# A change to a kernel

A Trainium2 kernel in raw Bass. Each change is traced through the code before it is run; then its result is given, and at the end why.

## The inputs

From the reference program:

~~~python
D_MODEL = 1024
BATCH = 1
SEQ = 1024
DEPTH = 1
MEM_LEN = 256
NORM_EPS = 1e-6
MLA_HEADS = 8
MLA_NOPE_DIM = 64
MLA_ROPE_DIM = 32
MLA_QK_DIM = MLA_NOPE_DIM + MLA_ROPE_DIM
MLA_V_DIM = 64
MLA_Q_RANK = 192
MLA_KV_RANK = 128
ROPE_BASE = 10000.0
Q_BLOCK = 128
HG_HEADS = 4
HG_KEY_DIM = 128
HG_VAL_DIM = 128
HG_CHUNK = 64
MLA_WIDTH = MLA_HEADS * MLA_V_DIM
HG_FWIDTH = HG_HEADS * HG_KEY_DIM
HG_WIDTH = HG_HEADS * HG_VAL_DIM
MIX_WIDTH = MLA_WIDTH + HG_WIDTH
IN_SIZES = (MLA_Q_RANK, MLA_KV_RANK, MLA_ROPE_DIM, HG_FWIDTH, HG_FWIDTH, HG_FWIDTH, HG_WIDTH, HG_WIDTH)
IN_WIDTH = sum(IN_SIZES)
X_HEADS = 4
X_HEAD_DIM = D_MODEL // X_HEADS
MOE_GROUPS = 8
MOE_PER_GROUP = 8
MOE_EXPERTS = MOE_GROUPS * MOE_PER_GROUP
MOE_TOP_K = 2
MOE_HIDDEN = 256
MOE_BLOCK = 128
_first_inputs = first_inputs
SSM_GROUP = 16
SSM_WIDTH = D_MODEL // 2
SSM_GROUPS = SSM_WIDTH // SSM_GROUP
SSM_STATE = 64
CONV_WIDTH = D_MODEL
CONV_K = 3
D_FF = 4 * D_MODEL
DT_MIN = 1e-3
DT_MAX = 1e-1
def setup_inputs(seed=0):
    out = dict(first_inputs(seed))
    for name, value in second_inputs(seed + 1).items():
        if name != "x":
            out[name + "_2"] = value
    return out
def setup_inputs(seed=0):
    import zlib
    import numpy as np
    out = dict(_drawn_inputs(seed))
    spreads = {}
    factors = {'norm_ffn': 8.0,
     'moe_w_group': 3.831,
     'moe_b_group': 8.0,
     'moe_w_expert': 4.103,
     'moe_b_expert': 8.0,
     'moe_w_gate': 3.809,
     'moe_w_up': 3.583,
     'moe_w_down': 3.585,
     'norm_mix_g_2': 59.373,
     'b_in_2': 59.419,
     'lam_re_2': 64.0,
     'lam_im_2': 64.0,
     'log_dt_2': 64.0,
     'ssm_b_re_2': 64.0,
     'ssm_b_im_2': 64.0,
     'ssm_c_re_2': 64.0,
     'ssm_c_im_2': 64.0,
     'ssm_d_2': 200.0,
     'w_glu_a_2': 3.276,
     'w_glu_b_2': 23.905,
     'conv_b_2': 200.0,
     'norm_mlp_g_2': 200.0,
     'norm_final_g_2': 22.885}
    for name, (base, spread) in spreads.items():
        noise = np.random.default_rng([zlib.crc32(name.encode()), seed]).standard_normal(out[name].shape)
        drawn = base * np.exp(spread * noise) if base else spread * noise
        out[name] = jnp.asarray(drawn.astype(out[name].dtype))
    for name, factor in factors.items():
        out[name] = (out[name] * factor).astype(out[name].dtype)
    return out
~~~

## The kernel

This version passes the check below. Parts that the changes do not touch are left out, as marked.

~~~python
import math
from contextlib import ExitStack
import numpy as np
import concourse.bass as bass
from concourse import mybir
P = 128
F32 = mybir.dt.float32
F32R = mybir.dt.float32r
BF16 = mybir.dt.bfloat16
I32 = mybir.dt.int32
ALU = mybir.AluOpType
ACT = mybir.ActivationFunctionType
AX = mybir.AxisListType.X
T = 1024
NT = T // P
D = 1024
KD = D // P
EPS = 1e-6
CH = 512
# ... lines 20 to 22 left out
HALF = ROPE // 2
# ... lines 24 to 27 left out
MEM = 256
XH, XD = 4, 256
G, PG, E, EH = 8, 8, 64, 256
# ... lines 31 to 33 left out
NBLK = PAIRED + OVB
# ... lines 35 to 46 left out
    def __init__(self, eng, sem, tally):
        self.eng, self.sem, self.tally = eng, sem, tally
# ... lines 49 to 54 left out
        self.nc, self.ctx, self.n, self.live, self.spent, self.held = nc, ctx, 0, [], [], []
# ... lines 56 to 60 left out
    def chain(self, name, eng):
        sem, tally = self.own[name]
        return Chain(eng, sem, tally)
    def sem(self, name):
        self.n += 1
        self.live.append(self.nc.alloc_semaphore(f"{name}_{self.n}"))
        return self.live[-1]
    def hold_sem(self, name):
        self.held.append(self.nc.alloc_semaphore(name))
        return self.held[-1]
# ... lines 71 to 73 left out
    def recycle(self, most=60):
        if len(self.live) > most:
            self.spent += self.live
            self.live = []
# ... lines 78 to 84 left out
    def keep_busy(self, bank, n):
        for _ in range(n):
            self.nc.tensor.matmul(bank[:, 0:P], self.ident[:], self.ones[:], start=True, stop=True)
def sbuf(ctx, nc, name, shape, dt=F32):
    return ctx.enter_context(nc.sbuf_tensor(name, shape, dt))
def twins(ctx, nc, name, other, shape):
    tensor = sbuf(ctx, nc, name, shape)
    return tensor, nc.alloc_sbuf_tensor_at(other, shape, F32, offset=nc.sbuf_base - 4 * math.prod(shape[1:]))
# ... lines 93 to 96 left out
    rows = a["x"][0].rearrange("(m p) d -> p m d", p=P)
# ... lines 98 to 131 left out
def norm_transpose(c, name, src, dst, gain, tiles, keep=None):
# ... lines 133 to 135 left out
        junk = sbuf(ctx, nc, f"{name}_junk", [P, D])
        ssq = sbuf(ctx, nc, f"{name}_ssq", [P, tiles])
        rstd = sbuf(ctx, nc, f"{name}_rstd", [P, tiles])
        normed = sbuf(ctx, nc, f"{name}_normed", [P, 2, D])
        ps = psum(ctx, nc, f"{name}_ps", 4)
        squared, scale_ready, row_ready, turned, evacuated = [
            c.sem(f"{name}_{x}") for x in ("squared", "scale_ready", "row_ready", "turned", "evacuated")]
        kept = [c.sem(f"{name}_kept{b}") for b in range(2)]
# ... lines 144 to 189 left out
def norm_split(c, name, src, dst, gain, tiles, room=None, loads=(), arrived=None, fetch=None,
               gain_in=None, ahead=None, first=None, stream=None, following=None, sums_of=None):
# ... lines 192 to 195 left out
    tiles = len(blocks)
    rows = lambda n: blocks[n][0][:, blocks[n][1]]
    part = lambda n, i: blocks[n][2][i][:, :, blocks[n][1] * P:(blocks[n][1] + 1) * P]
    with ExitStack() as ctx:
        ssq = sbuf(ctx, nc, f"{name}_ssq", [P, tiles])
        rstd = sbuf(ctx, nc, f"{name}_rstd", [P, tiles])
        if room is None:
            room = sbuf(ctx, nc, f"{name}_room", [P, 3 * D])[:]
        junk, normed = room[:, 2 * D:3 * D], room[:, 0:2 * D].rearrange("p (b d) -> p b d", b=2)
        ps = psum(ctx, nc, f"{name}_ps", 8)
        summed, rooted, inverted, row_ready, turned, high_ready, evacuated = [c.sem(f"{name}_{x}") for x in (
            "summed", "rooted", "inverted", "row_ready", "turned", "high_ready", "evacuated")]
# ... lines 208 to 211 left out
        sums = lambda m: ps[:, 2 * (m % 4):2 * (m % 4) + 2, :].rearrange("p b (k t) -> p (b k) t", t=P)
# ... lines 213 to 313 left out
    def __init__(self, w, rows, src, evacuate, engine, tokens=None, then=None, finish=None, after=0,
                 ready=None, tiles=None, places=None):
        self.tiles, self.places = tiles, places
        self.w, self.rows, self.evacuate, self.engine, self.then = w, rows, evacuate, engine, then
        self.src, self.nk, self.finish, self.after, self.ready = src, w.shape[1], finish, after, ready
        self.tokens = tokens or (lambda b: slice(b * P, (b + 1) * P))
class Stream:
    def __init__(self, c, ctx, name, kp=2, cuts=2, at=None):
# ... lines 322 to 332 left out
    def begin(self, sp, jobs):
        for s, (_, _, w) in enumerate(self.pieces(jobs)[:2]):
            self.load(sp, s, w)
        self.started = 2
# ... lines 337 to 339 left out
        raw, (high, _) = self.first_pieces(self.pieces(jobs)[0][2])
# ... lines 341 to 343 left out
        raw, (high, low) = self.first_pieces(self.pieces(jobs)[0][2])
        dve.wait_ge(ready, 1)
        self.c.nc.vector.tensor_tensor(low.bitcast(F32R), raw, high, ALU.subtract).then_inc(done, 1)
def project(c, name, stream, jobs, banks=8, source=None, source_at=0, side=None, following=None, fetch=None, tail=None,
            busy=(0, 0)):
# ... lines 349 to 351 left out
    n, started, before, precut = len(pieces), stream.started, list(c.arrivals), stream.precut
    tiles = [list(j.tiles or range(banks)) for j in jobs]
    places = [list(j.places or range(banks)) for j in jobs]
    multiplied = [sum(len(tiles[i]) for i, _, _ in pieces[:s]) for s in range(n + 1)]
    stream.started = stream.precut = 0
# ... lines 357 to 360 left out
        ps = psum(ctx, nc, f"{name}_ps", banks if side and side.banks else 8)
# ... lines 362 to 367 left out
        high_ready, low_ready, products = [c.sem(f"{name}_{x}") for x in ("high_ready", "low_ready", "products")]
        next_high, next_low = c.sem(f"{name}_next_high"), c.sem(f"{name}_next_low")
        emptied = {e: c.sem(f"{name}_{e}_emptied") for e in ("scalar", "vector")}
# ... lines 371 to 380 left out
        def part(s, which):
            return stream.cut[:, s % cuts, which, :, :pieces[s][2].shape[-1]]
# ... lines 383 to 524 left out
        ps = psum(ctx, nc, f"{name}_ps", 8)
        turned, high_ready, emptied = [c.sem(f"{name}_{x}") for x in ("turned", "high_ready", "emptied")]
        sums = lambda n: ps[:, n % 8].rearrange("p (k t) -> p k t", t=P)
# ... lines 528 to 551 left out
        ps = psum(ctx, nc, f"{name}_ps", 8)
        turned = c.sem(f"{name}_turned")
        out = [c.sem(f"{name}_out{e}") for e in range(2)]
        def run(eng, copy, parity):
            for n in range(parity, len(items), 2):
                eng.wait_ge(turned, n + 1)
                evacuate(n, ps[:, n % 8], copy).then_inc(out[parity], 1)
# ... lines 559 to 588 left out
        bias = sbuf(ctx, nc, f"{name}_bias", [P, n])
        total = sbuf(ctx, nc, f"{name}_total", [P, n])
        inv = sbuf(ctx, nc, f"{name}_inv", [P, n])
        scored, bias_ready, probs_ready, turned, mixed, stored = [
            c.sem(f"{name}_{x}") for x in
            ("scored", "bias_ready", "probs_ready", "turned", "mixed", "stored")]
        copied = [c.sem(f"{name}_copied{s}") for s in range(nsb)]
# ... lines 596 to 695 left out
        top, bias, total, inv = [sbuf(ctx, nc, f"{name}_{x}", [P, n]) for x in ("top", "bias", "total", "inv")]
        scored, bias_ready, probs_ready, scaled, turned, mixed, stored = [
            c.sem(f"{name}_{x}") for x in
            ("scored", "bias_ready", "probs_ready", "scaled", "turned", "mixed", "stored")]
        copied = [c.sem(f"{name}_copied{s}") for s in range(nsb)]
# ... lines 701 to 707 left out
        def due(x):
            p, e = divmod(x, 4)
            heads = [0] if x < 0 else [1] if x == 0 else [2 * p + 2] if e == 1 else [2 * p + 3] if e == 3 else []
            return x + 1 if x + 1 < n // per else None, [h for h in heads if h < MH]
# ... lines 712 to 835 left out
    meaned, rooted = c.sem(f"{name}_meaned"), c.sem(f"{name}_rooted")
# ... lines 837 to 851 left out
def wide_norm(c, name, x, junk, ssq, width, gain, store=None):
    nc = c.nc
    c.recycle()
    tiles, groups = x.shape[1], x.shape[2]
    rooted, scaled = c.sem(f"{name}_rooted"), c.sem(f"{name}_scaled")
# ... lines 857 to 887 left out
    for part in (PI_A, PI_B, PI_C):
# ... lines 889 to 892 left out
    do = c.chain("gpsimd", pool)
# ... lines 894 to 900 left out
        do(nc.gpsimd.affine_select(out=blocks(now), in_=blocks(c.ones[:]), compare_op=ALU.is_ge, fill=0.0,
                                   base=0, pattern=[[-w, P // w], [0, w]], channel_multiplier=1))
        do(nc.gpsimd.affine_select(out=blocks(now), in_=blocks(now), compare_op=ALU.is_ge, fill=0.0,
                                   base=w - 1, pattern=[[w, P // w], [0, w]], channel_multiplier=-1))
# ... lines 905 to 916 left out
        whole, mine = lies("hg_whole", [P, 2, 2, T // 2], 48), lies("hg_mine", [P, 2, T], 56)
# ... lines 918 to 920 left out
        ps = psum(ctx, nc, "hg_ps", 8)
# ... lines 922 to 925 left out
        merged, turned, copied, update, stepped, summed, evacuated = [per_slot(n) for n in (
            "merged", "turned", "copied", "update", "stepped", "summed", "evacuated")]
# ... lines 928 to 1124 left out
    def vector(self, dve, s):
        pass
    def scalar(self, act, s):
        pass
# ... lines 1129 to 1134 left out
    def gpsimd(self, pool):
        pass
# ... lines 1137 to 1145 left out
    def sums(self, m):
        ps, b = (self.tail_ps, 2 * m) if m < NT // 2 else (self.ps, 4 + 2 * (m % 2))
        return ps[:, b:b + 2].rearrange("p b (k t) -> p (b k) t", t=P)
    def part(self, m, i):
        return self.dst[i][:, :, m * P:(m + 1) * P]
# ... lines 1151 to 1200 left out
    def scalar(self, act, s):
        for m in {1: (4, 5), 2: (6,), 3: (7,)}.get(s, ()):
            self.high(act, m)
    def vector(self, dve, s):
        for m, step in {0: ((4, "scale"), (5, "scale")), 1: ((4, "low"), (6, "scale"), (5, "low"), (7, "scale")),
                        2: ((6, "low"),), 3: ((7, "low"),)}.get(s, ()):
            self.scale(dve, m) if step == "scale" else self.low(dve, m)
# ... lines 1208 to 1233 left out
    def vector(self, dve, s):
        if self.dve is None:
            self.dve = self.vector_steps(dve)
        self.turn(self.dve, s, 2.5)
    def scalar(self, act, s):
        if self.act is None:
            self.act = self.scalar_steps(act)
        self.turn(self.act, s, 1.5)
# ... lines 1242 to 1554 left out
PRODUCTS = (("A11", "B11", 0, True), ("A12", "B21", 1, True), ("S2", "T2", 0, False), ("S4", "B22", 1, True),
            ("S1", "T1", 0, False), ("S3", "T3", 1, True), ("A22", "T4", 1, False))
TAKES = ((("11", True),), (("11", False),), (("21", True),), (("12", True),), (("12", False), ("22", True)),
# ... lines 1558 to 1561 left out
USES = {name: q for q, names in enumerate(PRODUCTS) for name in names[:2]}
FINAL = ("11", "12", "22", "21")
SLOTS = {"B11": (0, 1), "T1": (0, 2), "B21": (1, 1), "T2": (2, 3), "T4": (2, 4), "B22": (3, 1), "T3": (3, 2)}
# ... lines 1565 to 1573 stand in the diff
class Beside:
    def opened(self, ps):
        pass
    def fetch(self, sp):
# ... lines 1578 to 1586 left out
    def scalar(self, act, g):
        pass
    def scalar_end(self, act):
        pass
    def vector(self, dve, g):
        pass
# ... lines 1593 to 1600 left out
    def vector_end(self, dve):
        pass
    def opening(self, pe):
        pass
    def before(self, pe, g):
# ... lines 1606 to 1608 left out
    def tensor_end(self, pe):
        pass
class Sevens:
    def __init__(self, c, name, units, slots, sums, a_ring, w_ring, beside, started=1, keep=False):
        self.c, self.nc, self.units, self.name, self.beside, self.started = c, c.nc, units, name, beside, started
        self.slots, self.sums, self.a_ring, self.w_ring = slots, sums, a_ring, w_ring
        sem = lambda n: (c.hold_sem if keep else c.sem)(f"{name}_{n}")
# ... lines 1616 to 1618 left out
        self.summed, self.products, self.added, self.copied, self.made = [sem(n) for n in (
            "summed", "products", "added", "copied", "made")]
        self.adds, self.copies = [], []
        adds = copies = 0
        for u, unit in enumerate(units):
# ... lines 1624 to 1630 stand in the diff
        return g // 14, g % 14 // 2, g % 2
    def at(self, u, q):
        return 7 * u + q
    def split(self, u, name, h):
# ... lines 1635 to 1669 left out
    def act_ready(self, eng, u, name, h):
        made = self.units[u].made
# ... lines 1672 to 1675 left out
    def high_a(self, act, g):
# ... lines 1677 to 1687 left out
    def high_w(self, act, g):
# ... lines 1689 to 1695 left out
    def low_a(self, dve, g):
# ... lines 1697 to 1702 left out
    def low_w(self, dve, g):
        u, q, h = self.piece(g)
        dve.wait_ge(self.w_high, g + 1)
        self.nc.vector.tensor_tensor(self.w_part(g, 1).bitcast(F32R), self.w_slot(PRODUCTS[q][1], h),
                                     self.w_part(g, 0), ALU.subtract).then_inc(self.w_low, 1)
    def sum(self, dve, u, name, h):
        nc, out = self.nc, self.a_sum(name, h)
        if name == "S1":
            self.act_ready(dve, u, "A22", h)
            self.act_ready(dve, u, "A21", h)
            if u:
                dve.wait_ge(self.a_low, self.split(u - 1, "S1", h))
            ins = nc.vector.tensor_tensor(out, self.a_block(u, "A22", h), self.a_block(u, "A21", h), ALU.subtract)
        elif name == "S2":
            if u:
                dve.wait_ge(self.a_low, self.split(u - 1, "S3", h))
            dve.wait_ge(self.summed, self.sum_done(u, "S1", h))
            ins = nc.vector.scalar_tensor_tensor(out, self.a_sum("S1", h), -1.0, self.a_block(u, "A11", h),
                                                 ALU.mult, ALU.subtract)
        elif name == "S4":
            dve.wait_ge(self.a_low, self.split(u, "S2", h))
            ins = nc.vector.scalar_tensor_tensor(out, self.a_block(u, "A12", h), -1.0, self.a_sum("S2", h),
                                                 ALU.mult, ALU.subtract)
        else:
            dve.wait_ge(self.a_low, self.split(u, "S4", h))
# ... lines 1728 to 1739 stand in the diff
            if first and self.units[u].free:
                self.units[u].free(eng, block)
            if first and self.units[u].made == "rows" and block == "11":
                eng.wait_ge(self.beside.rows.turned, 6)
            for tile in range(4):
                ps, at = self.ps[:, 4 * PRODUCTS[q][2] + tile], self.c_block(u, block, tile)
                eng.wait_ge(self.products, 4 * g + tile + 1)
                if mine == "scalar":
                    if len(TAKES[q]) > 1:
                        eng.wait_ge(self.added, adds + tile + 1)
                    nc.scalar.activation(at, ps, ACT.Copy, scale=-1.0 if q in NEGATIVE else 1.0).then_inc(
                        self.copied, 1)
# ... lines 1752 to 1763 stand in the diff
                    self.added, 1)
    def close(self, eng, u, q):
        for block in [b for b, first in TAKES[q] if not first]:
            for h in range(2):
                eng.wait_ge(self.added, self.adds[self.at(u, q)] + 2 * h + 2)
                self.units[u].close[1](eng, block, h).then_inc(self.made, 1)
    def bank_free(self, pe, u, q, tile):
        if q in (0, 1):
            u, q = u - 1, (4, 6)[q]
        else:
# ... lines 1774 to 1780 stand in the diff
        if n:
            pe.wait_ge(self.added, self.adds[self.at(u, q)] + 4 * (n - 1) + tile + 1)
    def multiply(self, pe, g, tile):
        u, q, h = self.piece(g)
        _, _, banks, opens = PRODUCTS[q]
# ... lines 1786 to 1795 left out
    def begin(self, sp):
        for name, slot in (("B22", 2), ("B11", 0), ("B21", 1)) if self.started else (("B11", 0), ("B22", 2), ("B21", 1)):
            for h in range(2):
                self.load(sp, 0, name, slot, h)
    def first_sums(self, pool, u):
        for name, times in (("B11", 1), ("B12", 2)):
            for h in range(2):
                self.filled(pool, u, 2, h, times)
                self.load_more(pool, u, name, 2, h)
    def added_by(self, u, q, tile):
        return self.adds[self.at(u, q)] + tile + 1
    def run(self):
        c, nc, beside = self.c, self.nc, self.beside
        units, n = self.units, 14 * len(self.units)
        with ExitStack() as ctx:
            self.ps = psum(ctx, nc, f"{self.name}_ps", 8)
            beside.opened(self.ps)
            with nc.Block() as block:
# ... lines 1814 to 1828 left out
                def _(pool):
                    c.clear()
                    for u in range(len(units)):
                        if u or not self.started:
                            self.first_sums(pool, u)
                        for name, slot, was in (("B12", 0, "B11"), ("B21", 2, "T2"), ("B12", 3, "B22")):
                            for h in range(2):
                                pool.wait_ge(self.w_low, self.split(u, was, h))
# ... lines 1837 to 1839 left out
                def _(act):
# ... lines 1841 to 1846 left out
                    for g in range(n):
                        u, q, h = self.piece(g)
                        if g + 2 < n:
                            self.high_w(act, g + 2)
                            beside.between(act, g)
                            self.high_a(act, g + 2)
                        beside.scalar(act, g)
                        if g and h == 0:
# ... lines 1855 to 1861 stand in the diff
                def _(dve):
                    for g in range(self.started, 2):
                        if not self.started:
                            self.low_a(dve, g)
                        self.low_w(dve, g)
# ... lines 1867 to 1898 left out
def mix_first(c, a, x):
    nc = c.nc
    with ExitStack() as ctx:
        s = lambda n, shape, dt=F32: sbuf(ctx, nc, n, shape, dt)
        hT, high = twins(ctx, nc, "mix_hT", "mix_high", [P, KD, T])
# ... lines 1904 to 1913 left out
        lies = lambda n, shape, kb: nc.alloc_sbuf_tensor_at(n, shape, F32, offset=home + 1024 * kb)
        with ExitStack() as hg:
# ... lines 1916 to 1921 left out
            def s(n, shape, dt=F32):
                t = nc.alloc_sbuf_tensor_at(n, shape, dt, offset=behind[0])
                behind[0] += -(-4 * math.prod(shape[1:]) // 32) * 32
                return t
# ... lines 1926 to 1950 left out
            with low_:
                stream = Stream(c, low_, "mix_w", kp=1, cuts=3)
                low_.enter_context(nc.sbuf_tensor("mix_small", [P, (behind[0] - nc.sbuf_base) // 4], F32))
# ... lines 1954 to 2005 left out
    def __init__(self, c, a, x, back, kv_jobs):
        self.c, self.a, self.x, self.back, self.kv_jobs = c, a, x, back, kv_jobs
        self.turned = MemoryTurned(c, c.memory)
        self.next_high, self.next_low = c.sem("mix_out_next_high"), c.sem("mix_out_next_low")
# ... lines 2010 to 2027 left out
    def scalar(self, act, g):
        if g == 9:
            self.turned.scalar(act, 4)
        if g == 13:
            self.turned.beside_sums(act, None, None)
    def scalar_end(self, act):
        sv = self.sevens
        act.wait_ge(sv.w_low, sv.split(0, "T1", 1))
        self.c.memory.stream.first_high(act, self.kv_jobs, self.next_high)
# ... lines 2037 to 2041 left out
    def vector_end(self, dve):
        self.c.memory.stream.first_low(dve, self.kv_jobs, self.next_high, self.next_low)
        self.c.memory.stream.precut = 1
# ... lines 2045 to 2052 left out
    def tensor_end(self, pe):
        self.turned.first_split(pe)
        self.c.keep_busy(self.turned.tail_ps[:, 0], 8)
# ... lines 2056 to 2089 left out
class MemoryTurned(Side):
    def __init__(self, c, rows):
        self.c, self.nc, self.rows = c, c.nc, rows
        self.summed, self.rooted, self.inverted, self.row_ready, self.turned, self.high_ready, self.split = [
            c.sem(f"x_mem_{n}") for n in (
                "summed", "rooted", "inverted", "row_ready", "turned", "high_ready", "split")]
    def sums(self, m):
        return self.tail_ps[:, 2 * m:2 * m + 2].rearrange("p b (k t) -> p (b k) t", t=P)
    def part(self, m, i):
        return self.rows.memT[i][:, :, m * P:(m + 1) * P]
    def scalar(self, act, s):
# ... lines 2101 to 2104 left out
        for m in range(MEM // P):
            self.nc.scalar.activation(r.junk[:], r.mem[:, m], ACT.Square,
                                      accum_out=r.ssq[:, m:m + 1]).then_inc(self.summed, 1)
# ... lines 2108 to 2123 left out
    def turn(self, pe, m):
        pe.wait_ge(self.row_ready, m + 1)
# ... lines 2126 to 2129 left out
    def beside_sums(self, act, added, before):
        for m in range(MEM // P):
            act.wait_ge(self.turned, m + 1)
            self.nc.scalar.activation(self.part(m, 0).bitcast(F32R), self.sums(m), ACT.Copy).then_inc(
                self.high_ready, 1)
    def after_sum(self, dve, b):
        if b is None:
            for m in range(MEM // P):
                dve.wait_ge(self.high_ready, m + 1)
                self.nc.vector.tensor_tensor(self.part(m, 1).bitcast(F32R), self.sums(m), self.part(m, 0),
                                             ALU.subtract).then_inc(self.split, 1)
    def last_stores(self, sp):
# ... lines 2142 to 2174 stand in the diff
            dve.wait_ge(self.rooted, m + 1)
            nc.vector.reciprocal(self.rstd[:, m:m + 1], self.rstd[:, m:m + 1]).then_inc(self.inverted, 1)
            if m >= 2:
                dve.wait_ge(self.turned, m - 1)
# ... lines 2179 to 2213 stand in the diff
        do(nc.vector.tensor_tensor(self.gain, self.gain, self.other, ALU.mult))
        for m in range(MEM // P):
            do(nc.vector.tensor_tensor(self.squares, self.keys(m), self.keys(m), ALU.mult))
            yield 1.3
# ... lines 2218 to 2249 stand in the diff
    n = XH * NT
    EARLY = {n - 10: (0, True), n - 8: (0, False), n - 6: (1, True), n - 4: (1, False)}
    place = lambda i: divmod(i, NT)
    probs, probsT = rows.probs, rows.probsT
    items = [("k", m, g) for m in range(nk) for g in range(2)] + [("q", m, g) for g in range(2) for m in range(NT)]
    with ExitStack() as ctx:
# ... lines 2256 to 2258 left out
        top, bias, total, inv = [sbuf(ctx, nc, f"{name}_{x}", [P, n]) for x in ("top", "bias", "total", "inv")]
# ... lines 2260 to 2264 left out
        mixed = [c.sem(f"{name}_mixed{d}") for d in range(2)]
        copied = [c.sem(f"{name}_copied{e}") for e in range(2)]
# ... lines 2267 to 2280 left out
        def copy_probs(eng, copy, i):
            eng.wait_ge(turned, i + 1)
            g, e = divmod(i, per)
            if g >= 2:
                eng.wait_ge(mixed[1], g - 1)
            copy(probsT[:, g % 2, :, e * P:(e + 1) * P],
                 ps_t[:, i % 2, :MEM].rearrange("p (j t) -> p j t", t=P)).then_inc(copied[i % 2], 1)
        def store(eng, copy, g, d):
            h, half = divmod(g * per, NT)
            eng.wait_ge(mixed[d], g + 1)
            copy(out[:, 2 * h + d, half * P:half * P + CH], ps_o[:, (2 * g + d) % 3]).then_inc(stored[d], 1)
        with nc.Block() as block:
# ... lines 2293 to 2298 stand in the diff
            @block.tensor
            def _(pe):
                for k, (what, m, g) in enumerate(items):
# ... lines 2302 to 2308 left out
                def scores(i):
                    h, m = place(i)
                    if i == 0:
                        for e in range(2):
                            pe.wait_ge(taken_in[e], len(items) // 2)
# ... lines 2314 to 2379 left out
            def _(act):
# ... lines 2381 to 2390 left out
                for i in range(n + per + 2):
# ... lines 2392 to 2397 left out
                    if i in EARLY:
# ... lines 2399 to 2401 left out
                        (following.high_w if w else following.high_a)(act, g)
def cross_first(c, a, x):
    nc = c.nc
    kv_cols = 2 * XH * XD
    rows, base = c.memory, nc.sbuf_base
    with ExitStack() as ctx:
# ... lines 2408 to 2417 stand in the diff
        gain, other = s("x_gain", [P, 2]), s("x_other", [P, 2])
        ssq, q_ssq = s("x_ssq", [P, MEM // P, XH]), s("x_q_ssq", [P, XH, NT])
        def job(src, dst, i, w, engine):
            copy = (lambda o, t: nc.scalar.activation(o, t, ACT.Copy)) if engine == "scalar" else (
# ... lines 2422 to 2428 stand in the diff
        def fetch(sp):
# ... lines 2430 to 2457 stand in the diff
        sv = self.sevens
        if g == 11:
            for m in range(NT // 2):
                act.wait_ge(sv.added, sv.added_by(0, 4, m))
                self.first_rows.root(act, m, sv.sums[1].rearrange("p a b -> p (a b)")[:, 0:D])
    def scalar_end(self, act):
        sv, rows = self.sevens, self.first_rows
        for m in range(NT // 2, rows.ROOTED):
            act.wait_ge(sv.added, sv.added_by(0, 6, m - NT // 2))
            rows.root(act, m, sv.sums[1].rearrange("p a b -> p (a b)")[:, 0:D])
# ... lines 2468 to 2471 left out
class FirstRows:
    ROOTED, SCALED = 6, 3
    def __init__(self, c, a, x, base):
# ... lines 2475 to 2505 left out
def router(c, a, x, gain, w1, w2, slot_tok, slot_row, oend, weights, xn, early, following):
    nc, ahead_rows = c.nc, c.first_rows
    c.recycle(0)
    NE = G + E
    down = 4 * 2 * (EH // P) * D
    over_weights = lambda name, shape, back: nc.alloc_sbuf_tensor_at(name, shape, F32, offset=nc.sbuf_base - back)
    hT = over_weights("ffn_hT", [P, KD, T], 3 * down + 4 * KD * T)
# ... lines 2513 to 2517 left out
    BUF = 7
# ... lines 2519 to 2785 left out
    def __init__(self, c, name, sem, xn, slot_tok, depth, rows, itok):
        self.nc, self.xn, self.slot_tok, self.depth, self.rows, self.itok = c.nc, xn, slot_tok, depth, rows, itok
        self.gathered = [sem(f"{name}_gathered{b}") for b in range(depth)]
        self.cleared, self.indexed, self.gathers = [sem(f"{name}_{x}") for x in ("cleared", "indexed", "gathers")]
        self.rows_turned = None
# ... lines 2791 to 2935 left out
    def __init__(self, c, a, xn, y, gain, slot_tok, slot_row, weights, gathers, oend, ov_expert, ov_count):
        self.c, self.nc, self.oend, self.ov_expert, self.ov_count = c, c.nc, oend, ov_expert, ov_count
        self.make = lambda base, banks: ExpertSteps(
            c, None, "moe", a, xn, y, gain, slot_tok, slot_row, BUFS, 1, 2, 3, weights, gathers, None, base, banks)
# ... lines 2940 to 3001 left out
def moe_first(c, a, x):
    nc = c.nc
    xn = nc.dram_tensor("ffn_rows", [T, D], F32).ap()
# ... lines 3005 to 3227 left out
    def vector(self, dve, s):
        if self.dve is None:
            self.dve = self.vector_steps(dve)
        self.turn(self.dve, s, 100.0)
    def scalar(self, act, s):
        if self.act is None:
            self.act = self.scalar_steps(act)
        self.turn(self.act, s, 100.0)
# ... lines 3236 to 3239 left out
    def sums(self, n):
        return self.ps[:, n % 4].rearrange("p (k t) -> p k t", t=P)
# ... lines 3242 to 3286 left out
    def vector(self, dve, s):
        if self.dve is None:
            self.dve = self.vector_steps(dve)
        self.turn(self.dve, s, 5.0)
# ... lines 3291 to 3358 left out
    def scalar_end(self, act):
        sv = self.sevens
        act.wait_ge(sv.a_low, sv.split(2, "S3", 1))
        self.stream.first_high(act, self.jobs, self.next_high)
# ... lines 3363 to 3370 left out
    def tensor_end(self, pe):
        sv = self.sevens
        pe.wait_ge(sv.added, sv.added_by(2, 4, 7))
        self.c.keep_busy(sv.ps[:, 0], 12)
# ... lines 3375 to 3383 left out
    def __init__(self, spaces):
        self.x = spaces
        self.dve = self.act = None
# ... lines 3387 to 3391 left out
    def scalar(self, act, s):
        if self.act is None:
            self.act = self.scalar_steps(act)
        self.turn(self.act, s, 100.0)
# ... lines 3396 to 3491 left out
class Recurrence(Side):
    banks, per = 4, 4
    TURN_B, RESPOND, TURN_U, DRIVE, LOCAL, OUT = 0, 8, 16, 24, 32, 40
    DECAYS = 21
    AT = {TURN_B: 4, RESPOND: 6, TURN_U: 10, DRIVE: 12, LOCAL: 17, OUT: 29}
    def __init__(self, spaces, parameters):
        self.x, self.parameters = spaces, parameters
        self.dve = self.act = self.pe = self.sp = None
        self.spent = 0.0
# ... lines 3501 to 3511 left out
    def scalar(self, act, s):
        if self.act is None:
            self.act = self.scalar_steps(act)
        self.turn(self.act, s, 100.0)
# ... lines 3516 to 3668 left out
    def gpsimd(self, pool):
        x, nc = self.x, self.x.nc
        pool.wait_ge(x.made, self.DRIVE + 8)
        nc.gpsimd.memset(x.toe, 0.0).then_inc(x.toe_zero, 1)
# ... lines 3673 to 3759 left out
def mix_second(c, a, x):
# ... lines 3761 to 3764 left out
    with ExitStack() as ctx:
# ... lines 3766 to 3770 left out
        residual = nc.dram_tensor("residual", [P, NT * D], F32).ap()
# ... lines 3772 to 3776 left out
        with ExitStack() as early:
# ... lines 3778 to 3809 left out
            input_job = [Job(columns(w_in[:, 0:SW], 0), True, pair, lambda b, ps: v.tensor_tensor(
# ... lines 3811 to 3915 left out
    def sums(self, m):
        b = 4 * (m // 4) + 2 * (m % 2)
        return self.ps[:, b:b + 2].rearrange("p b (k t) -> p (b k) t", t=P)
# ... lines 3919 to 3922 left out
    def __init__(self, sevens, at, jobs_before, closing):
        self.sevens, self.at, self.before, self.closing = sevens, at, jobs_before, closing
# ... lines 3925 to 3929 left out
    def gpsimd(self, pool):
        self.sevens.first_sums(pool, 0)
# ... lines 3932 to 3945 left out
    def __init__(self, c, unit, gate, mixed, kept_gate, gate_back):
        self.nc, self.unit, self.gate, self.mixed, self.kept_gate, self.back = c.nc, unit, gate, mixed, kept_gate, gate_back
        self.closed = c.sem("last_block_closed")
# ... lines 3949 to 3959 left out
    def __init__(self, rows, final, units, fetch):
        self.rows, self.final, self.fetch, self.last = rows, final, fetch, 14 * (units - 1)
# ... lines 3962 to 3983 left out
    def scalar_end(self, act):
        sv = self.sevens
        self.final.roots(act, range(NT // 2, NT), sv.added, sv.added_by(self.last // 14, 6, 0) - 1 - NT // 2)
    def vector(self, dve, g):
        for m in {10: (0, 1), 11: (2,), 14: (4, 5)}.get(g, ()):
            self.rows.scale(dve, m)
# ... lines 3990 to 4001 left out
    def vector_end(self, dve):
        for m in range(NT // 2, NT):
            self.final.scale(dve, m)
# ... lines 4005 to 4013 left out
def out_and_mlp(c, a, x, t1, residual, moved, base):
# ... lines 4015 to 4033 left out
    for j in range(DFF // T):
        at = slice(j * T, (j + 1) * T)
        units += [Unit(normed, a["w_ff1_2"][0, :, at].rearrange("(k p) n -> p k n", p=P), hidden, True, "rows",
                       close=("vector", square)),
                  Unit(hidden, a["w_ff2_2"][0, at].rearrange("(k p) n -> p k n", p=P), x, False, "hidden")]
    room = normed[:].rearrange("p k t -> p (k t)")
    final = FinalNorm(c, a, x, room[:, 0:D], room[:, D:2 * D], fin_ssq, fin_rstd)
    back = residual.rearrange("p (m d) -> p m d", d=D)
    def fetch(sp):
# ... lines 4043 to 4050 left out
class FinalNorm:
    def __init__(self, c, a, x, gain, junk, ssq, rstd):
# ... lines 4053 to 4089 left out
def program(nc, a, out, stages=("mix", "cross", "moe", "mix2")):
    with ExitStack() as ctx:
        c = Core(nc, ctx)
        c.out, c.stored = out, c.hold_sem("result_stored")
        c.relay = c.hold_sem("s5_parameters_laid_out")
        c.relaid = nc.dram_tensor("s5_laid_out", [P, S5_RAW + 8 * P + 9 * KD], F32).ap()
        x, c.x_cut = twins(ctx, nc, "x", "x_cut", [P, NT, D])
        c.ident, c.ones, c.before, c.row = [sbuf(ctx, nc, n, [P, P]) for n in ("ident", "ones", "before", "row")]
        c.col, c.eps = [sbuf(ctx, nc, n, [P, 1]) for n in ("col", "eps")]
        c.shares = [sbuf(ctx, nc, f"moe_w{k + 1}", [P, NT]) for k in range(2)]
        c.results = nc.dram_tensor("expert_results", [2 * T, D], F32).ap()
        c.memory = MemoryRows(c, a)
# ... lines 4102 to 4119 left out
~~~

## The check

Each version is built for the chip and then run in the instruction-level simulator with its race detector on. The run must end, and the outputs must be finite and agree with the reference within bounds. A version can fail by a data race, a semaphore race, a deadlock, NaN or inf, wrong values, a read of memory that it has not written, or a refusal by the build. The simulator fills memory that was never written with NaN and refuses most reads of bytes that still belong to an earlier tile. The race detector takes semaphore waits and drains, with what follows from them, as order. Queue order serves between TensorE's matmuls and transposes, except in the row-tile case below; on another engine it does not order a compute instruction's write after an earlier compute instruction's read, whatever the distance. It also counts as data races, when nothing orders them, two engines on one PSUM bank and 32-partition quadrant, reads included; two matmuls from different row tiles of one tiling mode into one bank and quadrant; and two Pool instructions in which different Q7 cores both read or both write the same 16 partitions, the cores being counted from each operand's start partition. A wait on an engine's compute instruction covers its earlier compute instructions. Most reads of SBUF or PSUM bytes last written under another tensor's name are refused, padding included.

## Change 1, to the kernel above

~~~diff
--- before.py
+++ after.py
@@ -1565,9 +1565,10 @@
 MORE = (1, 0, 3, 1)
 RING = 3
 class Unit:
-    def __init__(self, act, w, dst, up, made=None, back=None, close=None, free=None):
+    def __init__(self, act, w, dst, up, made=None, back=None, close=None, free=None, fresh=None):
         self.act, self.w, self.dst, self.up, self.made, self.back = act, w, dst, up, made, back
         self.close, self.free = close or (None, None), free
+        self.fresh = up if fresh is None else fresh
     def half(self, block, h):
         i, j = int(block[0]) - 1, int(block[1]) - 1
         return slice(4 * j + 2 * h, 4 * j + 2 * h + 2), slice(i * CH, (i + 1) * CH)
@@ -1624,7 +1625,7 @@
             for q, takes in enumerate(TAKES):
                 self.adds.append(adds)
                 self.copies.append(copies)
-                n_copies = sum(first and unit.up for _, first in takes)
+                n_copies = sum(first and unit.fresh for _, first in takes)
                 copies += 4 * n_copies
                 adds += 4 * (len(takes) - n_copies)
     def piece(self, g):
@@ -1728,12 +1729,12 @@
             ins = nc.vector.tensor_tensor(out, self.a_block(u, "A11", h), self.a_block(u, "A21", h), ALU.subtract)
         ins.then_inc(self.summed, 1)
     def take(self, eng, u, q, mine):
-        nc, up = self.nc, self.units[u].up
+        nc, fresh = self.nc, self.units[u].fresh
         adds, copies = self.adds[self.at(u, q)], self.copies[self.at(u, q)]
         g = 14 * u + 2 * q + 1
         back = self.units[u].back
         for block, first in TAKES[q]:
-            if (first and up) != (mine == "scalar"):
+            if (first and fresh) != (mine == "scalar"):
                 continue
             if back and first:
                 eng.wait_ge(back[block], 16)
@@ -1752,12 +1753,12 @@
                     continue
                 if not first:
                     before = [n for n, t in enumerate(TAKES) if (block, True) in t][0]
-                    if up:
+                    if fresh:
                         eng.wait_ge(self.copied, self.copies[self.at(u, before)] + tile + 1)
                     else:
                         k = [b for b, f in TAKES[before]].index(block)
                         eng.wait_ge(self.added, self.adds[self.at(u, before)] + 4 * k + tile + 1)
-                elif not up and u >= 2:
+                elif not fresh and u >= 2:
                     last = [n for n, t in enumerate(TAKES) if (block, False) in t][0]
                     eng.wait_ge(self.added, self.adds[self.at(u - 2, last)] + tile + 1)
                 nc.vector.tensor_tensor(at, at, ps, ALU.subtract if q in NEGATIVE else ALU.add).then_inc(
@@ -1774,7 +1775,7 @@
             q = (0, 1, 0, 1, 2, 3, 5)[q]
         if u < 0:
             return
-        copies = [b for b, first in TAKES[q] if first and self.units[u].up]
+        copies = [b for b, first in TAKES[q] if first and self.units[u].fresh]
         if copies:
             pe.wait_ge(self.copied, self.copies[self.at(u, q)] + tile + 1)
         n = len(TAKES[q]) - len(copies)
@@ -1855,7 +1856,7 @@
                             was, q_was, _ = self.piece(g - 1)
                             if units[was].close[0] == "scalar":
                                 self.close(act, was, q_was)
-                        if h and units[u].up:
+                        if h and units[u].fresh:
                             self.take(act, u, q, "scalar")
                     beside.scalar_end(act)
                 @block.vector
@@ -2142,33 +2143,46 @@
         pass
 class RowsNorm(Side):
     banks = 6
-    def __init__(self, c, x, dst, gain, room, ssq, rstd, small_in):
+    def __init__(self, c, x, dst, gain, room, ssq, rstd, small_in, kept):
+        self.kept, self.x_kept, self.sevens = kept, [c.sem(f"x_rows{j}_kept") for j in range(4)], None
         self.c, self.x, self.dst, self.gain, self.ssq, self.rstd = c, x, dst, gain, ssq, rstd
         self.small_in = small_in
         self.junk, self.normed = room[:, 2 * D:3 * D], room[:, 0:2 * D].rearrange("p (b d) -> p b d", b=2)
-        self.summed, self.rooted, self.inverted, self.row_ready, self.turned, self.high_ready, self.split = [
-            c.hold_sem(f"x_rows_{n}") for n in (
-                "summed", "rooted", "inverted", "row_ready", "turned", "high_ready", "split")]
+        self.summed, self.rooted, self.inverted, self.row_ready, self.turned, self.copied = [
+            c.hold_sem(f"x_rows_{n}") for n in ("summed", "rooted", "inverted", "row_ready", "turned", "copied")]
     def sync(self, sp, s):
+        if s in range(4):
+            sp.dma_start(self.kept[:, 2 * s:2 * s + 2], self.x[:, 2 * s:2 * s + 2]).then_inc(self.x_kept[s], 16)
+        if s == 5:
+            sp.wait_ge(self.x_kept[0], 16)
+            sp.wait_ge(self.row_ready, 2)
+            self.sevens.begin(sp)
         if s is None:
             sp.wait_ge(*self.small_in)
+    def gpsimd(self, pool):
+        self.sevens.first_sums(pool, 0)
     def due(self, s, lag):
         return [m for m in range(NT) if 1 + 7 * m // 4 + lag == s]
     def sums(self, m):
         return self.ps[:, 2 * (m % 3):2 * (m % 3) + 2].rearrange("p b (k t) -> p (b k) t", t=P)
-    def part(self, m, i):
-        return self.dst[i][:, :, m * P:(m + 1) * P]
     def scalar(self, act, s):
         nc = self.c.nc
         for m in self.due(s, 1):
             act.wait_ge(self.turned, m + 1)
-            nc.scalar.activation(self.part(m, 0).bitcast(F32R), self.sums(m), ACT.Copy).then_inc(self.high_ready, 1)
+            nc.scalar.activation(self.dst[:, :, m * P:(m + 1) * P], self.sums(m), ACT.Copy).then_inc(self.copied, 1)
         for m in self.due(s, -1):
             nc.scalar.activation(self.junk, self.x[:, m], ACT.Square,
                                  accum_out=self.ssq[:, m:m + 1]).then_inc(self.summed, 1)
             act.wait_ge(self.summed, m + 1)
             nc.scalar.activation(self.rstd[:, m:m + 1], self.ssq[:, m:m + 1], ACT.Sqrt, bias=self.c.eps[:, 0:1],
                                  scale=1.0 / D).then_inc(self.rooted, 1)
+        if s is None:
+            act.wait_ge(self.row_ready, NT)
+            for kept in self.x_kept[1:]:
+                act.wait_ge(kept, 16)
+            act.wait_ge(self.copied, NT // 2)
+            self.sevens.high_w(act, 0)
+            self.sevens.high_a(act, 0)
     def vector(self, dve, s):
         nc = self.c.nc
         for m in self.due(s, -1):
@@ -2179,35 +2193,57 @@
             dve.wait_ge(self.inverted, m + 1)
             nc.vector.scalar_tensor_tensor(self.normed[:, m % 2], self.x[:, m], self.rstd[:, m:m + 1], self.gain,
                                            ALU.mult, ALU.mult).then_inc(self.row_ready, 1)
-        for m in self.due(s, 1):
-            dve.wait_ge(self.high_ready, m + 1)
-            nc.vector.tensor_tensor(self.part(m, 1).bitcast(F32R), self.sums(m), self.part(m, 0),
-                                    ALU.subtract).then_inc(self.split, 1)
+        if s is None:
+            self.sevens.low_w(dve, 0)
+            self.sevens.low_a(dve, 0)
     def tensor(self, pe, s):
         nc = self.c.nc
         for m in self.due(s, 0):
             pe.wait_ge(self.row_ready, m + 1)
             if m >= 3:
-                pe.wait_ge(self.split, m - 2)
+                pe.wait_ge(self.copied, m - 2)
             for k in range(KD):
                 ins = nc.tensor.transpose(self.sums(m)[:, k], self.normed[:, m % 2, k * P:(k + 1) * P], self.c.ident[:])
             ins.then_inc(self.turned, 1)
-class KeyNorm(Side):
+class KeyNorm(Beside):
     def __init__(self, c, kv, q, ssq, q_ssq, squares, junk, gain, other):
         self.c, self.kv, self.q, self.ssq, self.q_ssq, self.gain, self.other = c, kv, q, ssq, q_ssq, gain, other
         self.squares, self.junk = squares, junk
         self.dve = self.act = None
+        self.steps, self.squared = Side(), 0
         self.summed, self.rooted, self.q_summed = [c.hold_sem(f"x_k_{n}") for n in ("summed", "rooted", "q_summed")]
     def keys(self, m):
         return self.kv[:, m, 0:XH * XD].rearrange("p (h d) -> p h d", d=XD)
-    def vector(self, dve, s):
+    def vector(self, dve, g):
         if self.dve is None:
             self.dve = self.vector_steps(dve)
-        self.turn(self.dve, s, 2.5)
-    def scalar(self, act, s):
-        if self.act is None:
-            self.act = self.scalar_steps(act)
-        self.turn(self.act, s, 4.0)
+        if g:
+            self.steps.turn(self.dve, g, 1.3)
+    def vector_end(self, dve):
+        self.steps.turn(self.dve, None, 0.0)
+    def scalar(self, act, g):
+        if g == 6:
+            act.wait_ge(self.summed, MEM // P)
+            self.c.nc.scalar.activation(self.ssq, self.ssq, ACT.Sqrt, bias=self.c.eps[:, 0:1],
+                                        scale=1.0 / XD).then_inc(self.rooted, 1)
+        for block, q, k, at in (("11", 1, 0, 4), ("12", 4, 0, 10), ("22", 5, 0, 12)):
+            for half in range(2):
+                if g == at + half:
+                    self.squares_of(act, block, q, 4 * k, (2 * half, 2 * half + 1))
+    def scalar_end(self, act):
+        self.squares_of(act, "21", 6, 0, range(4))
+    def squares_of(self, act, block, q, before, tiles):
+        i, j = int(block[0]) - 1, int(block[1]) - 1
+        for tile in tiles:
+            act.wait_ge(self.sevens.added, self.sevens.added_by(0, q, before + tile))
+            for h in (2 * j, 2 * j + 1):
+                m = 4 * i + tile
+                self.c.nc.scalar.activation(self.junk[:, self.squared % 2], self.q[:, m, h * XD:(h + 1) * XD],
+                                            ACT.Square, accum_out=self.q_ssq[:, h, m:m + 1]).then_inc(
+                                                self.q_summed, 1)
+                if self.squared:
+                    act.wait_ge(self.q_summed, self.squared)
+                self.squared += 1
     def vector_steps(self, dve):
         nc = self.c.nc
         do = self.c.chain("vector", dve)
@@ -2218,32 +2254,19 @@
             nc.vector.tensor_reduce(self.ssq[:, m], self.squares, AX, ALU.add).then_inc(self.summed, 1)
             dve.wait_ge(self.summed, m + 1)
             yield 1.1
+        while self.steps.piece < 8:
+            yield None
         dve.wait_ge(self.rooted, 1)
         do(nc.vector.reciprocal(self.ssq, self.ssq))
         for m in range(MEM // P):
             do(nc.vector.tensor_tensor(self.keys(m), self.keys(m), self.ssq[:, m].unsqueeze(2).to_broadcast(
                 [P, XH, XD]), ALU.mult))
             yield 1.3
-    def scalar_steps(self, act):
-        nc = self.c.nc
-        while self.piece < 2:
-            yield None
-        act.wait_ge(self.summed, MEM // P)
-        nc.scalar.activation(self.ssq, self.ssq, ACT.Sqrt, bias=self.c.eps[:, 0:1],
-                             scale=1.0 / XD).then_inc(self.rooted, 1)
-        yield 1.0
-        do = self.c.chain("scalar", act)
-        for h in range(XH):
-            while self.piece < 4 * (h // 2 + 1):
-                yield None
-            for m in range(NT):
-                act.wait_ge(self.emptied["vector"], NT * (h // 2) + m + 1)
-                ins = nc.scalar.activation(self.junk[:, (NT * h + m) % 2], self.q[:, m, h * XD:(h + 1) * XD],
-                                           ACT.Square, accum_out=self.q_ssq[:, h, m:m + 1])
-                ins.then_inc(self.q_summed, 1)
-                if NT * h + m:
-                    act.wait_ge(self.q_summed, NT * h + m)
-                yield 0.65
+    def tensor_end(self, pe):
+        sv = self.sevens
+        pe.wait_ge(sv.added, sv.added_by(0, 4, 3))
+        pe.wait_ge(sv.copied, sv.copies[sv.at(0, 4)] + 4)
+        self.c.keep_busy(sv.ps[:, 0], 14)
 def memory_attention(c, name, q, kv, kT, qT, gain, q_ssq, out, rows, following):
     nc = c.nc
     nk, per = MEM // P, CH // P
@@ -2293,6 +2316,7 @@
             @block.sync
             def _(sp):
                 following.begin(sp)
+                following.beside.rows_back(sp)
             @block.gpsimd
             def _(pool):
                 following.first_sums(pool, 0)
@@ -2408,10 +2432,9 @@
         s = lambda n, shape, dt=F32: sbuf(ctx, nc, n, shape, dt)
         kT = s("x_kT", [P, XH * 2, MEM])
         kv = s("x_kv", [P, MEM // P, kv_cols])
-        hT, high = twins(ctx, nc, "x_hT", "x_high", [P, KD, T])
-        low = s("x_low", [P, KD, T])
+        hT = s("x_hT", [P, KD, T])
+        s("x_q_room", [P, KD, T])
         q = s("x_q", [P, NT, XH * XD])
-        pair = (high, low)
         memT, stream = rows.memT, rows.stream
         assert nc.sbuf_base == rows.stream_at
         s("x_stream_place", [P, 6 * stream.kp * CH])
@@ -2422,7 +2445,6 @@
                 lambda o, t: nc.vector.tensor_copy(o, t))
             return Job(columns(w, i), True, src, lambda b, ps: copy(dst[:, b, i * CH:(i + 1) * CH], ps), engine)
         kv_jobs = [job(memT, kv, i, a["x_w_kv"][0], "scalar") for i in range(kv_cols // CH)]
-        q_jobs = [job(pair, q, i, a["x_w_q"][0], "vector") for i in range(D // CH)]
         small_in = c.hold_sem("x_gains_in")
         small = [(t[:], a[w][0].rearrange("(j p) -> p j", p=P)) for t, w in ((gain, "x_q_norm"), (other, "x_k_norm"))]
         room = q[:].rearrange("p m d -> p (m d)")[:, 0:3 * D]
@@ -2430,28 +2452,44 @@
             with nc.allow_non_contiguous_dma("small parameters"):
                 for t, src in small:
                     sp.dma_start(t, src).then_inc(small_in, 16)
-        project(c, "x_kv_up", stream, kv_jobs, banks=MEM // P, following=q_jobs, fetch=fetch,
-                side=RowsNorm(c, x, pair, rows.gains[:, 1], room, s("x_rows_ssq", [P, NT]), s("x_rows_rstd", [P, NT]),
-                              (small_in, 16 * len(small))))
+        c.recycle(0)
+        kept = nc.dram_tensor("x_kept", [P, NT, D], F32).ap()
+        rows_norm = RowsNorm(c, x, hT, rows.gains[:, 1], room, s("x_rows_ssq", [P, NT]), s("x_rows_rstd", [P, NT]),
+                             (small_in, 16 * len(small)), kept)
         norms = KeyNorm(c, kv, q, ssq[:], q_ssq[:], kT[:].rearrange("p (a b) t -> p a (b t)", a=XH)[:, :, 0:XD],
                         rows.gains[:, :, 0:XD], gain[:], other[:])
-        project(c, "x_q_up", stream, q_jobs, side=norms, busy=(0, 14))
+        lies = lambda n, shape, kb: nc.alloc_sbuf_tensor_at(n, shape, F32, offset=base + 1024 * kb)
+        slots = [lies(f"xq_raw{i}", [P, 4, CH], kb) for i, kb in enumerate((-32, 80, 145, 120))]
+        sums = [lies(f"xq_sum{i}", [P, 4, CH], 128 + 8 * i) for i in range(2)]
+        a_ring, w_ring = lies("xq_a_ring", [P, RING, 2, 2, CH], -24), lies("xq_w_ring", [P, RING, 2, 2, CH], 56)
+        queries = Unit(hT, a["x_w_q"][0].rearrange("(k p) n -> p k n", p=P), q, False, fresh=True)
+        rows_norm.sevens = norms.sevens = Sevens(c, "x_q", [queries], slots, sums, a_ring, w_ring, norms)
+        project(c, "x_kv_up", stream, kv_jobs, banks=MEM // P, fetch=fetch, side=rows_norm)
+        norms.sevens.run()
         c.recycle(0)
         mixed = nc.alloc_sbuf_tensor_at("x_mixed", [P, KD, T], F32, offset=base + 4 * (XH * 2 * MEM + MEM // P * kv_cols))
-        sevens = cross_out(c, a, x, mixed, base)
+        sevens = cross_out(c, a, x, mixed, base, kept)
         memory_attention(c, "x_attn", q, kv, kT, hT, gain, q_ssq[:], mixed, rows, sevens)
         sevens.beside.first_rows = c.first_rows = FirstRows(c, a, x, base)
         sevens.run()
-def cross_out(c, a, x, mixed, base):
+def cross_out(c, a, x, mixed, base, kept):
     lies = lambda n, shape, kb: c.nc.alloc_sbuf_tensor_at(n, shape, F32, offset=base + 1024 * kb)
     slots = [lies(f"xo_raw{i}", [P, 4, CH], 56 + 8 * i) for i in range(4)]
     sums = [lies(f"xo_sum{i}", [P, 4, CH], 156 + 8 * i) for i in range(2)]
     a_ring, w_ring = lies("xo_a_ring", [P, RING, 2, 2, CH], 88), lies("xo_w_ring", [P, RING, 2, 2, CH], 120)
-    unit = Unit(mixed, a["x_w_o"][0].rearrange("(k p) n -> p k n", p=P), x, False)
-    beside = RowsBeside()
+    back = {block: c.sem(f"x_block{block}_back") for block in ("11", "21", "12", "22")}
+    unit = Unit(mixed, a["x_w_o"][0].rearrange("(k p) n -> p k n", p=P), x, False, back=back)
+    beside = RowsBeside(x, kept, back)
     beside.sevens = Sevens(c, "x_out", [unit], slots, sums, a_ring, w_ring, beside, 2)
     return beside.sevens
 class RowsBeside(Beside):
+    def __init__(self, x, kept, back):
+        self.x, self.kept, self.back = x, kept, back
+    def rows_back(self, sp):
+        for block, sem in self.back.items():
+            i, j = int(block[0]) - 1, int(block[1]) - 1
+            at = (slice(None), slice(i * NT // 2, (i + 1) * NT // 2), slice(j * CH, (j + 1) * CH))
+            sp.dma_start(self.x[at], self.kept[at]).then_inc(sem, 16)
     def sync(self, sp):
         self.first_rows.last_stores(sp)
     def scalar(self, act, g):
~~~

### Trace

1. Hunks in order.
 - `Unit` gains `fresh` (default `up`). `n_copies`, `take`, `bank_free` and the ScalarE caller switch from `up` to `fresh`; these steer semaphores `added` and `copied`.
 - `RowsNorm` loses the high/low split. It writes one `hT` through `copied`, stores x to DRAM `kept` (four `x_kept` semaphores), and starts the query Sevens: `begin`, `first_sums`, `high_w/high_a`, `low_w/low_a`.
 - `KeyNorm` becomes a `Beside` whose squares follow `added_by`.
 - `memory_attention` queues `rows_back` on sync.
 - `cross_first` allocates `hT` and `x_q_room`, places slots, sums and rings by KiB offsets from `base`, and replaces the second `project` with `norms.sevens.run()`.
 - `cross_out` gets `back` semaphores and a `kept` argument.

2. `fresh` for old units: `fresh = up if fresh is None`, so every other unit counts as before. For the query unit `up=False, fresh=True`. Of the uses of `up` left in omitted lines, `c_block` decides the output's layout: `up=False` gives row-major output, as x has for x_out. `q` is [P, NT, XH*XD] = [P, 8, 1024], the shape of x. Closed.

3. Counts for the query unit. TAKES: q0 (11,first), q1 (11), q2 (21,first), q3 (12,first), q4 (12),(22,first); q5 and q6 lie in omitted lines. FINAL is 11, 12, 22, 21, so q5 finishes 22 and q6 finishes 21. Adds before each q: q1 at 0, q4 at 4, q5 at 8, q6 at 12. `squares_of` uses q1 with k=0, q4 with 0, q5 with 0 and q6 with 0, so the waits are 1..4, 5..8, 9..12 and 13..16. In q4 the copy to 22 goes to ScalarE and only 12 is an add. Blocks match.

4. Is the block index right? `squares_of` reads m = 4i+tile and heads 2j, 2j+1, that is columns 512j..512j+511 for block (i, j). `rows_back` uses rows 4i..4i+3 and columns 512j likewise. The slice `i * NT // 2` is 0 or 4, and `(i + 1) * NT // 2` is 4 or 8. Closed.

5. Can ScalarE deadlock on `added` in `KeyNorm.scalar`? At g=4 and 5 it waits for q1's adds, whose products come from g=2 and 3. Before that, ScalarE issued `high_w(act, 6)` and `high_a(act, 6)` at g=4. The PE needs pieces 2 and 3 high and low; ScalarE makes the high parts at g=0 and 1. At g=10 the square waits for q4's adds (pieces 8 and 9), made at g=6 and 7. At g=12 it waits for q5 (pieces 10 and 11), made at g=8 and 9. Does q4's add wait on ScalarE? PE piece 8 needs the banks of q2, hence the ScalarE copy of 21 taken in `if h and units[u].fresh` at a g whose position precedes g=10. The 12 add waits for `copied` of q3, taken at g=7. The 22 copy of q4 is taken at g=9, after `beside.scalar(act, 9)`, which does nothing. It waits `added, adds + tile + 1`, the VectorE adds of 12 on the same banks, which do not need ScalarE. Closed.

6. ScalarE at g=6 waits for `summed` = MEM // P = 2 from VectorE. `vector_steps` is turned with `if g: self.steps.turn(self.dve, g, 1.3)`. The body of `Side.turn` is left out; it evidently sets `piece` and runs costed steps. Two key tiles yield 1.3 and 1.1 each, 4.8 in all, at about 1.3 per g: done by g=4 or 5. VectorE reaches g=5 without ScalarE g=6 provided its adds do. `while self.steps.piece < 8` then holds the `rooted` wait back until g=8, after ScalarE's g=6. With g=None, `piece` compared with 8 might matter, but the generator passes that point at g=8 to 13. The remaining cost is 2.6. Closed.

7. `squares_of` and the `junk` double buffer: instruction k writes `junk[k % 2]` and afterwards waits `q_summed >= k`, so instructions 0..k-1 are done before k+1. Instruction k+1 overwrites the slot of k-1, covered. `junk` is `rows.gains[:, :, 0:XD]`, but `gains[:, 1]` is RowsNorm's gain, read by VectorE in the earlier block; the Block boundary lies between. Closed.

8. Memory map in KiB from `base`: kT 8 (0–8), kv 2*2048*4 B = 16 (8–24), hT 32 (24–56), x_q_room 32 (56–88), q 32 (88–120), stream place 6*kp*2 KiB. The old map had the twins at 24–56, low at 56–88 and q at 88–120, so nothing moved. Query Sevens: slots of 8 KiB at -32..-24, 80..88, 145..153, 120..128; sums 128–144; a_ring 3*2*2*512*4 = 24 KiB at -24..0; w_ring 56–80. w_ring and slot 1 fill x_q_room exactly. Slots 0 and a_ring cover -32..0.

9. What lies at -32..0 below `base`? `base = nc.sbuf_base` at the start of `cross_first`. In `program`, x and `x_cut` are twins, then ident, ones and other small tensors, then MemoryRows. The extent and order of the last pieces are left out. RowsNorm stores x to DRAM and `rows_back` restores it, which suggests that x occupies this region; x is 32 KiB (8*1024*4). Can -32..0 be x? The x allocation precedes `ident, ones, before, row` in the printed order (0.5 KiB each), unless x is the last. The `twins` call computes `nc.sbuf_base - 4*prod` for the alias only.

10. Correction of step 9 from other code: small tensors allocated after x (ident, ones, col, eps, shares) would move x's start further below base than -32. MemoryRows holds `stream_at` inside the later place (`assert nc.sbuf_base == rows.stream_at`), so some of its tensors lie above base at fixed offsets. If x were not at -32..0, an `a_ring` at -24..0 would overwrite ident, which later transposes need. The design's own sign is that slot 0 waits in `sync` for `x_kept[0]` and `row_ready >= 2` before `begin`: x rows 0 and 1 are 8 KiB, exactly slot 0. And `high_a` into a_ring waits `x_kept[1:]` and `row_ready >= NT`: rows 2..7 are 24 KiB, exactly -24..0. The offsets fit x only if the intermediate tensors are allocated elsewhere, and lines after 4102 are left out. The geometry matches to the row.

11. Does `begin` wait for enough? `started` defaults to 1, so the order is B22→slot 2, B11→slot 0, B21→slot 1. Slot 0 is x rows 0–1: read by the DMA (`x_kept[0]`), by VectorE normed 0–1 (`row_ready >= 2`), and by ScalarE squares for 0–1. The squares precede `summed`, `rooted`, `inverted` and `row_ready`, a chain of waits. Slot 2 is written at SLOTS B22 → slot 3, though: the map gives `"B22": (3, 1)` while `begin` loads into 2 with B22 and `first_sums` loads B11 and B12 over slot 2.

12. Resolving that: with `first_sums`, slot 2 first receives B22, then B11 and B12 are accumulated by `load_more`, giving T-sum material (T2 in slot 2); later B22 goes to slot 3. The x_out Sevens and the first mix Sevens run the same `begin`. Slot 2 is at 145–153; does that overlap the live stream? The stream place starts at 120. `kp` for memory is left out; if kp=2, it covers 120–144, and then small tensors follow: gain, other (8 B each), ssq, q_ssq, x_rows_ssq, x_rows_rstd. These are padded to 32 B: 32+32+32+128+32+32 = 288 B, under 1 KiB. So 144–145 holds the small tensors and 145–153 is free. Slot 3 (120) and sums (128–144) lie on the stream and are first written only after the kv project. The number 145 fits.

13. Slot 1 (80–88) and w_ring (56–80) are in x_q_room, unused during kv_up. RowsNorm's `room` is q 88–112, above them. `high_w(act, 0)` writes w_ring. Its source is `w_slot("B11")`, slot 0, loaded. Closed.

14. `high_a(act, 0)` reads A11 half 0 of `hT`: k 0–1, tokens 0–511, tiles 0–3, hence `act.wait_ge(self.copied, NT // 2)` = 4. In `s is None` this comes after the last pieces; tile 7 is in `due(14, 1)`, since 1+12+1 = 14, so tile 7 must lie within the pieces of project (16 at kp=2: kv 4 jobs, 4 pieces each) and all tiles copy before. Later reads of hT by ScalarE come after the Block. `low_a` needs `a_high`, VectorE. Closed.

15. Recycling: `c.recycle(0)` moves live semaphores to `spent`, cleared by `c.clear()` on Pool at the next block. The new `x_kept` and the Sevens' semaphores come from `c.sem` after `recycle(0)` and so are not spent there. Does `project`, `c.recycle()` with `most=60` spend the query Sevens' semaphores before `run`? Live then: 4 x_kept plus the Sevens' (25), under 60; the kv project adds its own after its recycle. `Sevens.run` shows no recycle. The old stream semaphores lie in `hold` or are omitted. `x_out`'s `back` semaphores are made after the second `recycle(0)`, like its Sevens, and memory_attention already kept those alive. Closed.

16. `rows_back` rewrites x after the query Sevens; x under its own name is restored by DMA, queued on sync after `begin`. Blocks of x are read by `take`: `if back and first: eng.wait_ge(back[block], 16)`. `first and not fresh` is VectorE, all four blocks wait before the first add. Non-first takes follow on VectorE. FirstRows reads after `added`. Each `kept` store was awaited by `x_kept` on ScalarE (1..3) and on SP (0) in an earlier block, so DRAM reads are ordered. The x_out slots begin at 56 and rings end at 172, off x. Closed.

17. PSUM on `run`: KeyNorm's `tensor_end` waits `added_by(0, 4, 3)` and `copied` copies+4 for bank 0, then writes `sv.ps[:, 0]`. q6 uses PRODUCTS bank set 1 (banks 4–7) and q5 set 1; q4 set 0 is the last there. Closed. In RowsNorm, banks 0–5 turn on `copied, m - 2`: tile m uses set m % 3, freed by tile m-3. ScalarE is the only reader now. Closed.

18. Weighing. The counts, PSUM handover, recycling and restoration close. The riskiest new access is slot 0 and a_ring over x at -32..0, held by `x_kept`, `row_ready` and `copied`; the layout of the tensors just below `base` is not printed, but the byte partition matches x's rows exactly. The forecast is a pass, with residual risk in unseen `sync` and `first_sums` placement.

Verdict before the run: it passes the check (chance of passing: 69 in 100).

### Result

The version read memory that it had not written, or went out of bounds.

~~~text
RuntimeError: Attempt to read data for sbuf tensor eps (id: 13) accessed memory that's potentially conflicting with
  - xq_a_ring_7636 (line 2461, 
~~~

## Trying a fix

The message, cut after "line 2461", says that a read of `eps` (id 13) meets bytes of `xq_a_ring_7636`. `program` allocates `x`, then `ident`, `ones`, `before`, `row`, `col`, `eps` and `shares`, so `x` cannot end at `base`. These small tensors alone take 4*512 + 2*32 + 2*32 = 2176 bytes. `xq_a_ring`, placed by change 1 at -24 with a length of 24 KiB, ends at `base` and covers `eps`; the square root at `g == 6` likely makes the read. Step 10 weighed this and dismissed it. `xq_raw0` at -32 has the same slip: it starts at least 2176 bytes into `x` and reaches row 2, which `x_kept[0]` and `row_ready` 2 do not release. Both tensors need the start of `x` itself; recording it beside `twins` also allows for whatever `MemoryRows` may allocate.

~~~diff
--- before.py
+++ after.py
@@ -2460,7 +2460,9 @@
                         rows.gains[:, :, 0:XD], gain[:], other[:])
         lies = lambda n, shape, kb: nc.alloc_sbuf_tensor_at(n, shape, F32, offset=base + 1024 * kb)
-        slots = [lies(f"xq_raw{i}", [P, 4, CH], kb) for i, kb in enumerate((-32, 80, 145, 120))]
+        over_x = lambda n, shape, kb: nc.alloc_sbuf_tensor_at(n, shape, F32, offset=c.x_at + 1024 * kb)
+        slots = [over_x("xq_raw0", [P, 4, CH], 0)]
+        slots += [lies(f"xq_raw{i + 1}", [P, 4, CH], kb) for i, kb in enumerate((80, 145, 120))]
         sums = [lies(f"xq_sum{i}", [P, 4, CH], 128 + 8 * i) for i in range(2)]
-        a_ring, w_ring = lies("xq_a_ring", [P, RING, 2, 2, CH], -24), lies("xq_w_ring", [P, RING, 2, 2, CH], 56)
+        a_ring, w_ring = over_x("xq_a_ring", [P, RING, 2, 2, CH], 8), lies("xq_w_ring", [P, RING, 2, 2, CH], 56)
         queries = Unit(hT, a["x_w_q"][0].rearrange("(k p) n -> p k n", p=P), q, False, fresh=True)
         rows_norm.sevens = norms.sevens = Sevens(c, "x_q", [queries], slots, sums, a_ring, w_ring, norms)
@@ -4133,4 +4135,5 @@
         c.relaid = nc.dram_tensor("s5_laid_out", [P, S5_RAW + 8 * P + 9 * KD], F32).ap()
         x, c.x_cut = twins(ctx, nc, "x", "x_cut", [P, NT, D])
+        c.x_at = nc.sbuf_base - 4 * NT * D
         c.ident, c.ones, c.before, c.row = [sbuf(ctx, nc, n, [P, P]) for n in ("ident", "ones", "before", "row")]
         c.col, c.eps = [sbuf(ctx, nc, n, [P, 1]) for n in ("col", "eps")]
~~~

`xq_raw0` now takes bytes 0 to 8 KiB of `x`, rows 0 and 1, and `xq_a_ring` takes 8 to 32 KiB, rows 2 to 7. These are the rows that the waits release and `rows_back` restores, so `eps` and its neighbours stay untouched. No count or space total changes. The risk is a second fault behind the first, in the later query pieces, the restored `x` or left-out lines; a pass is the likelier result. Chance of passing: 80 in 100.

The patched version passed the check.

The run confirms the placement: with both tensors counted from the start of `x` the check passes, though the patched version was not run on a chip. It cures the fault and gives up no overlap and no part of the change. The two moves were not tested apart, so a hazard of `xq_raw0` on row 2 is not proven by a run. "2*32" for `col` and `eps` assumes padding; their values alone take 4 bytes each.

## Why change 1 failed

The rule is the check's: most reads of SBUF or PSUM bytes last written under another tensor's name are refused. Before the change nothing in the printed lines of `cross_first` was placed below `base`; the query projection worked on `pair` and the stream, both above it. A chip would be harmed too: the ring's values would stand where the bias of the square root is read.

The trace in hindsight. Step 10 went wrong. It saw that later small tensors would move `x` further down, then let "The geometry matches to the row" outweigh that and left unchecked its own condition, that "the intermediate tensors are allocated elsewhere". Sizes of 8 and 24 KiB show how the author divided `x`, not where `x` starts. Four printed tensors of 512 bytes, allocated after `x` with the same `sbuf` call, refute the offsets on their own.

Step 10's "exactly slot 0" and "exactly -24..0" and step 11's "Slot 0 is x rows 0–1" are false as well. The overlap of slot 0 with row 2 was a second slip, which no run reported; the patched version lacks it, because its slot 0 starts at `c.x_at`. Step 18 rested on step 10.

Three smaller slips change no conclusion. In step 5 the adds of 12 do need ScalarE: under `if fresh:` they wait for `copied` of q3, which ScalarE raises at g=7, before it waits for these adds. Step 13's `room` is 3*D floats, 12 KiB, so it covers 88–100 and not 88–112. In step 16 it is the x_out sums that end at 172, while the rings end at 144; its "off x" holds, since those buffers all lie above `base`.

To carry over. When a change lays scratch over a dead tensor by an offset back from a later `sbuf_base`, add up in bytes every allocation still held between that tensor and that base, or count from the tensor's own start; sizes that fit the tensor do not prove that the start does.
